# A change to a kernel

A Trainium2 kernel in Tile. Each change is traced through the code before it is run; then its result is given, and at the end why.

## The inputs

From the reference program:

~~~python
D_MODEL = 2048
BATCH = 1
SEQ = 256
DEPTH = 2
N_MIXERS = 2
N_MLSTM = (DEPTH + 1) // 2
N_GDN = DEPTH // 2
CHUNK = 64
EPS = 1e-6
ML_H = 4
ML_DV = D_MODEL // ML_H
ML_DQK = ML_DV // 2
GATE_SOFTCAP = 15.0
GK_H = 16
GV_H = 32
GD_K = 128
GD_V = 128
CONV_K = 4
MEM_LEN = 256
XA_H = 4
XA_DH = 128
D_FF = 4 * D_MODEL
ML_SPLITS = np.cumsum([ML_H * ML_DQK, ML_H * ML_DQK, ML_H * ML_DV, ML_H * ML_DV, ML_H]).tolist()
ML_IN = 2 * ML_H * ML_DQK + 2 * ML_H * ML_DV + 2 * ML_H
GDN_QKV = 2 * GK_H * GD_K + GV_H * GD_V
GDN_SPLITS = np.cumsum([GDN_QKV, GV_H * GD_V, GV_H]).tolist()
GDN_IN = GDN_QKV + GV_H * GD_V + 2 * GV_H
kernel_name = "hybrid_mlstm_gdn_memxattn_sandwich"
_drawn_inputs = setup_inputs
def setup_inputs(seed: int = 0) -> dict:
    key = jax.random.key(seed)
    ks = jax.random.split(key, 24)
    f32 = jnp.float32
    def nrm(k, shape, fan_in):
        return jax.random.normal(k, shape, f32) * (fan_in ** -0.5)
    def gain(k, shape):
        return 1.0 + 0.02 * jax.random.normal(k, shape, f32)
    dt = jnp.exp(jax.random.uniform(ks[20], (N_GDN, GV_H), f32) * (math.log(0.1) - math.log(0.001)) + math.log(0.001))
    return {
        "x": jax.random.normal(ks[0], (BATCH, SEQ, D_MODEL), f32),
        "mem": jax.random.normal(ks[1], (BATCH, MEM_LEN, D_MODEL), f32),
        "norm_g": gain(ks[2], (DEPTH, 6, D_MODEL)),
        "mem_norm_g": gain(ks[3], (D_MODEL,)),
        "w_mem_kv": nrm(ks[4], (D_MODEL, 2 * XA_H * XA_DH), D_MODEL),
        "w_xq": nrm(ks[5], (DEPTH, D_MODEL, XA_H * XA_DH), D_MODEL),
        "w_xo": nrm(ks[6], (DEPTH, XA_H * XA_DH, D_MODEL), XA_H * XA_DH),
        "w_up": nrm(ks[7], (DEPTH, D_MODEL, D_FF), D_MODEL),
        "w_down": nrm(ks[8], (DEPTH, D_FF, D_MODEL), D_FF),
        "mlstm_w_in": nrm(ks[9], (N_MLSTM, D_MODEL, ML_IN), D_MODEL),
        "mlstm_b_gates": jnp.concatenate([0.1 * jax.random.normal(ks[10], (N_MLSTM, ML_H), f32),
                                          3.0 + 3.0 * jax.random.uniform(ks[11], (N_MLSTM, ML_H), f32)], axis=-1),
        "mlstm_head_g": gain(ks[12], (N_MLSTM, ML_H * ML_DV)),
        "mlstm_w_out": nrm(ks[13], (N_MLSTM, ML_H * ML_DV, D_MODEL), ML_H * ML_DV),
        "gdn_w_in": nrm(ks[14], (N_GDN, D_MODEL, GDN_IN), D_MODEL),
        "gdn_conv_w": nrm(ks[15], (N_GDN, CONV_K, GDN_QKV), CONV_K),
        "gdn_a_log": jnp.log(jax.random.uniform(ks[16], (N_GDN, GV_H), f32, 1.0, 16.0)),
        "gdn_dt_bias": dt + jnp.log(-jnp.expm1(-dt)),
        "gdn_norm_g": gain(ks[17], (N_GDN, GD_V)),
        "gdn_w_out": nrm(ks[18], (N_GDN, GV_H * GD_V, D_MODEL), GV_H * GD_V),
    }
def setup_inputs(seed=0):
    import zlib
    import numpy as np
    out = dict(_drawn_inputs(seed))
    spreads = {}
    factors = {}
    for name, (base, spread) in spreads.items():
        noise = np.random.default_rng([zlib.crc32(name.encode()), seed]).standard_normal(out[name].shape)
        drawn = base * np.exp(spread * noise) if base else spread * noise
        out[name] = __import__('jax').numpy.asarray(drawn.astype(out[name].dtype))
    for name, factor in factors.items():
        out[name] = (out[name] * factor).astype(out[name].dtype)
    return out
~~~

## The kernel

This version passes the check below. Parts that the changes do not touch are left out, as marked.

~~~python
from contextlib import ExitStack
import concourse.bass as bass
from concourse import mybir
from concourse.masks import make_identity
from concourse._compat import with_exitstack
F32 = mybir.dt.float32
F32R = mybir.dt.float32r
AF = mybir.ActivationFunctionType
ALU = mybir.AluOpType
AX = mybir.AxisListType
PSUM = bass.MemoryType.PSUM
P = 128
T = 256
D = 2048
KB = D // P
UK = 4
UN = 512
EPS = 1e-6
ML_H, ML_DQK, ML_DV = 4, 256, 512
CAP = 15.0
GV_H, GK_H = 32, 16
GDN_QKV, GDN_Z = 8192, 4096
XA_H, XA_DH = 4, 128
D_FF = 8192
NQ = 8
FQ = D_FF // NQ
FK = FQ // P
FULL = (1, 2, 3, 4, 5)
URGENT = 200
COL_MEM, COL_HEAD, COL_GDN, COL_CONV = 192, 208, 224, 256
SOLVE_FROM = 6
class Weights:
    def __init__(self, tc, ctx, ahead, bufs):
        self.nc, self.tc = tc.nc, tc
        self.raw = ctx.enter_context(tc.tile_pool(name="wraw", bufs=bufs[0]))
        self.hi = ctx.enter_context(tc.tile_pool(name="whi", bufs=bufs[1]))
        self.lo = ctx.enter_context(tc.tile_pool(name="wlo", bufs=bufs[2]))
        self.plan, self.ready, self.ahead, self.done, self.taken = [], [], ahead, 0, 0
        self.first, self.splits, self.n_pair = 0, None, 0
    def add(self, key, w, k0, kn, n0, nn, tall=False):
        kk, un = (kn, P) if tall else (UK * P, UN)
        for n in range(n0, n0 + nn, un):
            w_n = min(un, n0 + nn - n)
            for k in range(k0, k0 + kn, kk):
                self.plan.append((key, w[k : min(k + kk, k0 + kn), n : n + w_n], None))
    def add_pair(self, key, w, k0, n0, parts, whole):
        src = w[k0 : k0 + 2 * P, n0 : n0 + 2 * UN]
        self.plan += [(key, src, (part, whole)) for part in parts]
    def begin_pair(self, key, src, part, whole):
        nc, i = self.nc, self.done
        nf = 4 if part else 3
        if part == 0:
            self.n_pair += 1
            if whole:
                raw = self.rawp.tile([P, UK, UN], F32, tag=f"xs{self.n_pair % 2}", name=f"rawp{i}")
                rows_ = [raw[:, 0:2, :], raw[:, 2:4, :]]
            else:
                rows_ = [self.raw.tile([P, 2, UN], F32, tag="raw", name=f"raw{i}_{r}") for r in range(2)]
# ... lines 59 to 61 left out
        (rows_, raw), sums = self.rows, self.sums
        hi, lo = [], []
        def split():
            ht = self.hi.tile([P, UK, UN], F32R, tag="hi", name=f"hi{i}")
            lt = self.lo.tile([P, UK, UN], F32R, tag="lo", name=f"lo{i}")
# ... lines 67 to 76 left out
            t = self.tsum.tile([P, UK, UN], F32, tag="tsum", name=f"tsum{i}")
# ... lines 78 to 93 left out
    def begin(self, place=None):
# ... lines 95 to 103 left out
        hi, lo, tiles, halves = [], [], [], []
        def take_tiles():
            if place:
                for j in range(kb):
                    for to, t in zip((hi, lo), place(j)):
                        to.append(t)
                return
            tiles.append(self.hi.tile([P, kb, un], F32R, tag="hi", name=f"hi{i}"))
            tiles.append(self.lo.tile([P, kb, un], F32R, tag="lo", name=f"lo{i}"))
            for to, t in zip((hi, lo), tiles):
                to += [t[:, j, :] for j in range(kb)]
        hb = kb // 2
        for k0 in range(0, kb, hb):
            raw = self.raw.tile([P, hb, un], F32, tag="raw", name=f"raw{i}_{k0}")
# ... lines 118 to 142 left out
    def prefetch(self, n):
        while self.done < min(len(self.plan), self.taken + n):
            for half in self.begin():
                with self.tc.high_priority(offset=self.first):
                    ins = half()
                if self.splits is not None and ins:
                    self.splits.append(ins[1])
    def take(self, key, ahead=None):
        self.prefetch(ahead or self.ahead)
        k, hi, lo, kb, n = self.ready[self.taken]
        assert k == key, (k, key)
        self.ready[self.taken] = None
        self.taken += 1
        return hi, lo, kb, n
@with_exitstack
def trunk(ctx: ExitStack, tc, x, mem, norm_g, mem_norm_g, w_mem_kv, w_xq, w_xo, w_up, w_down,
# ... lines 159 to 161 left out
    V, S, G, PE = nc.vector, nc.scalar, nc.gpsimd, nc.tensor
    const = ctx.enter_context(tc.tile_pool(name="const", bufs=1))
    ws = Weights(tc, ctx, ahead=3, bufs=(4, 3, 3))
    ws.rawp = const
    acts = ctx.enter_context(tc.tile_pool(name="acts", bufs=1))
    tmp = ctx.enter_context(tc.tile_pool(name="tmp", bufs=2))
    small = ctx.enter_context(tc.tile_pool(name="small", bufs=2))
    ps = ctx.enter_context(tc.tile_pool(name="ps", bufs=1, space=PSUM))
# ... lines 170 to 205 left out
    ident = const.tile([P, P], F32, name="ident")
    make_identity(nc, ident)
    ones = const.tile([P, P], F32, name="ones")
    G.memset(ones, 1.0)
    warm = const.tile([P, 1], F32, name="warm")
    eps_t = const.tile([P, 1], F32, name="eps_t")
    G.memset(eps_t, EPS)
    def mask(m, op, mult):
        G.memset(m, 1.0)
        G.affine_select(out=m, in_=m, compare_op=op, fill=0.0, base=0, pattern=[[mult, P]], channel_multiplier=-mult)
        return m
    masks, tri_gt = const.tile([P, 2, P], F32, name="masks"), const.tile([P, P], F32, name="tri_gt")
    tri_lt, tri_le = mask(masks[:, 0, :], ALU.is_gt, 1), mask(masks[:, 1, :], ALU.is_ge, 1)
    mask(tri_gt, ALU.is_gt, -1)
    def behind(ins, *others):
        for o in others:
            tc.add_manual_dep(ins.ins, o.ins.name, mybir.DependencyInfo(
                mybir.DependencyClass.NoSync, mybir.DependencyReason.DATA), reason="issue order")
    cols = const.tile([P, 512], F32, name="cols")
    rows = acts.tile([P, 4, P], F32, tag="h15", name="rows")
    mrows = small.tile([KB, P], F32, tag="mrows", bufs=1, name="mrows")
# ... lines 227 to 229 left out
    bg = const.tile([P, 8], F32, name="bg")
    d_ = nc.scalar.dma_start(mrows, mem_norm_g.rearrange("(k p) -> k p", p=P))
    warmed = S.sqrt(warm, ones[:, 0:1])
    behind(warmed, d_)
    def gain(l, s, kb):
        c = (l * 6 + s) * 16 + kb
        return cols[:, c : c + 1]
    def psum(name):
        return ps.tile([P, 512], F32, tag="ps", bufs=3, name=name)
    def acc(name):
        return ps.tile([P, 512], F32, tag="acc", bufs=5, name=name)
    def t256(name, bufs=4):
        return tmp.tile([P, T], F32, tag="t256", bufs=bufs, name=name)
    def feed(tok, c, h, gains, then=None, every=False):
        banks = [psum(f"ltp{kb}") for kb in range(c * 4, c * 4 + 4, 2)]
        for t in range(2):
# ... lines 246 to 249 left out
        for kb, p_ in zip(range(c * 4, c * 4 + 4, 2), banks):
            if then:
                then.pop(0)(v)
            for j in range(2):
                a, v = split_into(h[kb + j], p_[:, j * T : (j + 1) * T], gains(kb + j))
                avs.append((a, v))
        return avs if every else (a, v)
    class Rms:
        def __init__(self, name, n=4):
            self.ss, self.name, self.n = small.tile([P, 2, n], F32, tag=f"ss{n}{name}", name="ss" + name), name, n
        def add(self, src, t, c):
            if self.n == 4:
                junk = tmp.tile([P, 512], F32, tag="pair", bufs=3, name="junk")
            else:
                junk = acts.tile([P, 1024], F32, tag="y0", name="junk")
            return S.activation(junk, src, AF.Square, accum_out=self.ss[:, t, c : c + 1])
        def sums(self):
            r = small.tile([P, 2], F32, tag="s" + self.name, name="s" + self.name)
            V.tensor_reduce(r, self.ss, AX.X, ALU.add)
            return r
        def rstd(self):
            r = self.sums()
            rsqrt(r, r, 1.0 / D, eps_t)
            return r
    def split_into(dst, src, scale=None):
        if scale is None:
            a = S.copy(dst[:, 0:T], src)
            return a, V.tensor_tensor(dst[:, T:], src, dst[:, 0:T], ALU.subtract)
        a = S.activation(dst[:, 0:T], src, AF.Copy, scale=scale)
        return a, V.scalar_tensor_tensor(dst[:, T:], src, scale, dst[:, 0:T], ALU.mult, ALU.subtract)
    def add_square(sums, src, first, eng):
        if first:
            S.activation(sums, src, AF.Square)
        else:
            sq = t256("sq")
            S.activation(sq, src, AF.Square)
            eng.tensor_tensor(sums, sums, sq, ALU.add)
    def token_sums(parts, name):
        p_ = psum(name)
        for i, s_ in enumerate(parts):
            for t in range(2):
                PE.matmul(p_[:, 2 * t : 2 * t + 2], s_[:, t * P : (t + 1) * P], ones[:, 0:2], start=(i == 0 and t == 0),
                          stop=(i == len(parts) - 1), skip_group_check=True)
        return p_[:, 0:4:2]
    def rsqrt(dst, src, scale, bias):
        S.activation(dst, src, AF.Sqrt, bias=bias, scale=scale)
        V.reciprocal(dst, dst)
    def spread(dst, col0, col1):
        for t, c in enumerate((col0, col1)):
            PE.matmul(dst[:, t * P : (t + 1) * P], c.to_broadcast([P, P]), ident, start=True, stop=True)
    class Bank:
        def __init__(self, t, wide):
            self.t, self.wide = t, wide
    def extra_unit(tag, t0):
        def place(j):
            if not isinstance(tag, str):
                return [tag.tile([P, 384], F32R, name=f"xw{i}{j}") for i in range(2)]
            return [acts.tile([P, UN], F32R, tag=f"{tag}{t0 + 4 * i + j}", name=f"xw{tag}{i}{j}") for i in range(2)]
        return ws.begin(place)
# ... lines 309 to 389 left out
    def prod_few(key, srcs):
        hi, _, nk, n = ws.take(key)
        a = acc(key)
        for k in range(nk):
            PE.matmul(a[: 2 * n], hi[k][:, : 2 * n], srcs[k][:, :], start=(k == 0), stop=(k == nk - 1))
        d = join(Bank(a, True), key, 2 * n)
        two = small.tile([2 * n, n], F32, tag="two" + key, bufs=1, name="two" + key)
        V.tensor_tensor(two, ident[: 2 * n, 0:n], ident[: 2 * n, n : 2 * n], ALU.add)
        p_ = psum(key + "p")
        for t in range(2):
            PE.matmul(p_[:, t * n : (t + 1) * n], d[: 2 * n, t * P : (t + 1) * P], two, start=True, stop=True)
        return p_[:, 0 : 2 * n].rearrange("p (t n) -> p t n", t=2)
    def prod_tok(key, srcs, n_ch, evac, after=None, post=None, start=None, free=None, split=False):
        nk = len(srcs)
        steps = [(c, k) for c in range(n_ch) for k in range(0, nk, UK)]
        accs, units, end = {}, {}, [None]
        def fetch(i):
            c, k = steps[i]
            if k == 0:
                if start:
                    start(c)
                for t in range(2):
                    accs[c, t] = acc(f"{key}{c}_{t}")
            units[i] = ws.take(key, 2 if i == 0 and nk == UK else None)
        def run(i, t, j0=0, j1=UK):
            c, k = steps[i]
            hi, lo, kb, n = units[i]
            a = accs[c, t]
            for j in range(j0, j1):
                kk = k + j
                sh, sl = srcs[kk][:, t * P : (t + 1) * P], srcs[kk][:, T + t * P : T + (t + 1) * P]
                PE.matmul(a, sh, hi[j], start=(kk == 0), stop=False)
                PE.matmul(a, sh, lo[j], start=False, stop=False)
                end[0] = PE.matmul(a, sl, hi[j], start=False, stop=(kk == nk - 1))
        def done(i, t):
            c, k = steps[i]
            if k + UK == nk:
                evac(c, t, accs[c, t])
        pairs, i = [], 0
        while i < len(steps):
            two = i == len(steps) - 2 and (post or split)
            pairs.append((i, i + 1) if two else (i,))
            i += len(pairs[-1])
        for p_ in pairs:
            last = p_[-1] == len(steps) - 1
            for i in p_:
                fetch(i)
                if post and post.more and i == len(steps) - 4:
                    held = ws.begin()
# ... lines 439 to 462 left out
            if after:
                for i in p_:
                    after(steps[i][1] // UK)
        return end[0]
    def join(b, name, n=P, dst=None):
        a = b.t
# ... lines 469 to 479 left out
    def new_x():
        return [const.tile([P, D], F32, tag=f"xs{t}", name=f"xs{t}") for t in range(2)]
    xt, x_d = new_x(), tc.dram_tile([2, P, D], F32, name="x_d")
    class Chunk:
        def __init__(self, c):
            self.c = c
        def __getitem__(self, at):
            p, t, s_ = at
            lo = s_.start or 0
            hi = UN if s_.stop is None else s_.stop
            return xt[t][p, self.c * UN + lo : self.c * UN + hi]
    xk = [Chunk(c) for c in range(4)]
    def park(i):
        t, c = divmod(i, 2)
        x_ = xt[t][:, c * 1024 : (c + 1) * 1024]
        S.copy(x_[:1, 0:1], x_[:1, 0:1])
        nc.gpsimd.dma_start(x_d[t, :, c * 1024 : (c + 1) * 1024], x_)
    def unpark():
        xt[:] = new_x()
        for t in range(2):
            nc.gpsimd.dma_start(xt[t], x_d[t])
    def new_h(n=KB):
        return [acts.tile([P, 2 * T], F32R, tag=f"h{k}", name=f"h{k}") for k in range(n)]
    def new_u(n=KB):
        return [acts.tile([P, 2 * T], F32R, tag=f"u{k}", name=f"u{k}") for k in range(n)]
    def spread_sb(r, name):
        p_ = psum(name)
        spread(p_, r[:, 0:1], r[:, 1:2])
        b = acts.tile([P, T], F32, tag="rb", bufs=2, name="rb")
        S.copy(b, p_[:, 0:T])
        return b
    class Scales:
        def __init__(self, rstd, name):
            self.rstd, self.name, self.made = rstd, name, None
        def _make(self):
            if self.made is None:
                r = self.rstd()
                self.made = (r, spread_sb(r, self.name + "_rb"))
            return self.made
        tok = property(lambda self: self._make()[0])
        row = property(lambda self: self._make()[1])
    class Post:
        def __init__(self, l, s, nxt, bias=None, warm=False, early=False):
            self.l, self.s, self.nxt, self.bias, self.g, self.r = l, s, nxt, bias, {}, {}
            self.warm, self.added, self.last_a, self.last_v, self.first = warm, None, None, None, None
            self.y = [acts.tile([P, 2, 512], F32, tag=f"y{c}", name=f"y{c}") for c in range(4)]
            self.rms, self.pre, self.h = Rms("post"), {}, [None] * KB
            self.early, self.more, self.y3 = early, None, {}
            for ch in range(4 if early else 2):
                self.load_gain(ch)
        def load_gain(self, ch):
            if self.early:
                self.g[ch] = acts.tile([P, 512], F32, tag=f"u{12 + ch}", name=f"g{ch}")
            else:
                self.g[ch] = tmp.tile([P, 512], F32, tag="gain", name=f"g{ch}")
            src = norm_g[self.l : self.l + 1, self.s, ch * 512 : (ch + 1) * 512]
            (nc.gpsimd if self.early else nc.sync).dma_start(self.g[ch], src.to_broadcast([P, 512]))
        def add(self, ch, t, a, first):
            d = self.y[ch][:, t, :]
            return S.copy(d, a) if first else V.tensor_tensor(d, a, d, ALU.add)
        def take(self, ch, t, a, plus=False):
            d = self.y[ch][:, t, :]
            if plus:
                self.added = self.add(ch, t, a, False)
                a = d
            self.rms.add(a, t, ch)
            if ch == 0 and t == 0 and not self.warm:
                S.sqrt(warm, self.rms.ss[:, 0, 0:1])
            if ch == 2:
                p_ = self.pre[t] = small.tile([P, 1], F32, tag=f"pre{t}", name="pre")
                self.later(V.tensor_reduce(p_, self.rms.ss[:, t, 0:3], AX.X, ALU.add))
                V.scalar_tensor_tensor(p_, p_, 1.0 / D, self.bias[:, t : t + 1] if self.bias is not None else eps_t,
                                       ALU.mult, ALU.add)
            if ch == 3:
                r = self.r[t] = small.tile([P, 1], F32, tag=f"rpost{t}", name="rpost")
                S.activation(r, self.rms.ss[:, t, 3:4], AF.Sqrt, bias=self.pre[t], scale=1.0 / D)
                self.invert = lambda: V.reciprocal(r, r)
                if self.nxt and t == 0:
                    self.invert()
                if not self.nxt:
                    self.y3[t] = tmp.tile([P, 512], F32, tag="pair", bufs=3, name="y3")
                    V.tensor_tensor(self.y3[t], a, self.g[ch], ALU.mult)
                    self.invert()
                    return
                self.late = lambda: V.tensor_tensor(d, a, self.g[ch], ALU.mult)
                if self.nxt and t == 0:
                    self.residual(0, 0)
                    self.first = self.residual(1, 0)
                    self.late()
                return
            self.later(V.tensor_tensor(d, a, self.g[ch], ALU.mult))
            if t == 1 and ch < 2 and not self.early:
                self.load_gain(ch + 2)
        def later(self, ins):
            if self.first:
                behind(ins, self.first)
        def residual(self, ch, t):
            x_, y_ = xk[ch][:, t, :], self.y3[t] if ch == 3 and self.y3 else self.y[ch][:, t, :]
            return V.scalar_tensor_tensor(x_, y_, self.r[t], x_, ALU.mult, ALU.add)
        def act(self, ins):
            if self.last_a and ins is not self.last_a:
                behind(ins, self.last_a)
            self.last_a = ins
        def vec(self, ins):
            if self.last_v and ins is not self.last_v:
                behind(ins, self.last_v)
            self.last_v = ins
        def half(self, ch, t):
            banks = [psum(f"lth{ch}") for _ in range(2)]
            for i in (0, 2, 1, 3):
                PE.transpose(banks[i // 2][:, i % 2 * P : (i % 2 + 1) * P], xk[ch][:, t, i * P : (i + 1) * P], ident)
            for i in (0, 2, 1, 3):
                kb = ch * 4 + i
                if t == 0:
                    self.h[kb] = acts.tile([P, 2 * T], F32R, tag=f"h{kb}", name=f"h{kb}")
                g_, d, s_ = gain(*self.nxt, kb), self.h[kb], banks[i // 2][:, i % 2 * P : (i % 2 + 1) * P]
                self.act(S.activation(d[:, t * P : (t + 1) * P], s_, AF.Copy, scale=g_))
                self.vec(V.scalar_tensor_tensor(d[:, T + t * P : T + (t + 1) * P], s_, g_, d[:, t * P : (t + 1) * P],
                                                ALU.mult, ALU.subtract))
        def both(self, ch):
            self.h[ch * 4 : ch * 4 + 4] = [acts.tile([P, 2 * T], F32R, tag=f"h{kb}", name=f"h{kb}")
                                           for kb in range(ch * 4, ch * 4 + 4)]
            for a, v in feed(xk[ch], ch, self.h, lambda k: gain(*self.nxt, k), every=True):
                self.act(a)
                self.vec(v)
        def square(self, half, t):
            self.act(self.x_rms.add(xt[t][:, half * 1024 : (half + 1) * 1024], t, half))
        def split(self, half):
            self.order(*half(self.order))
        def order(self, a, v):
            self.act(a)
            self.vec(v)
        def ahead(self):
            self.half(0, 0)
        def advance(self):
            if self.added:
                self.vec(self.added)
            self.half(1, 0)
            self.x_rms = Rms("x", 2)
            return self
        def between(self, i):
# ... lines 621 to 639 left out
            else:
                if self.early:
                    self.split(self.units[0][1])
                self.both(3)
                if self.more:
                    self.square(1, 1)
                for half in self.units[0][2 if self.early else 1 :] + self.units[1][: 1 if self.more else 2]:
                    self.split(half)
                if not self.more:
# ... lines 649 to 653 left out
    kv = kv_stack.enter_context(tc.tile_pool(name="kv", bufs=1))
    kmT = kv.tile([P, XA_H, T], F32, name="kmT")
    vm = kv.tile([P, 2, 512], F32, name="vm")
    mtok = [acts.tile([P, 2, 512], F32, tag=f"y{c}", name=f"mtok{c}") for c in range(4)]
    mrms, xrms = Rms("mem"), Rms("x")
    def load(dst, src, c):
        return nc.sync.dma_start(dst[c], src[0, :, c * 512 : (c + 1) * 512].rearrange("(t p) d -> p t d", p=P))
    def squares(rms, tok, c, after):
        for t in range(2):
            behind(rms.add(tok[c][:, t, :], t, c), after)
# ... lines 664 to 675 left out
    def warm_up(n, other=None):
        for _ in range(n):
            m = PE.matmul(idle[:, 0:P], ident, ones, start=True, stop=True)
            if other:
                behind(m, other)
        return m
# ... lines 682 to 686 left out
    def columns(i0, i1):
        cps = psum("cps")
        for i in range(i0, i1):
            PE.transpose(cps[:, i * P : (i + 1) * P], rows[:, i, :], ident)
        V.tensor_copy(cols[:, i0 * P : i1 * P], cps[:, i0 * P : i1 * P])
    mh, h0 = new_u(), new_h(15)
    last = []
    def chain(a, v):
        if last:
            behind(a, last[0])
            behind(v, last[1])
        last[:] = a, v
    def load_x(c):
        behind(V.memset(xk[c][:1, 0, 0:1], 0.0), splits[2 * c + 5])
        for t in range(2):
            nc.sync.dma_start(xk[c][:, t, :], x[0, t * P : (t + 1) * P, c * 512 : (c + 1) * 512])
# ... lines 703 to 717 left out
    def next_chunk(u, other):
        if u == 3:
            return None
        if u:
            squares(mrms, mtok, u - 1, last[0])
        if u < 2:
            first.extend(ws.begin())
        return mem_chunk(u + 1, other)
# ... lines 726 to 733 left out
    h0 += [acts.tile([P, 2 * T], F32R, tag="h15", name="h15")]
    def x_chunk(c):
        a = feed(xk[c], c, h0, lambda k: gain(0, 0, k))[0]
        if c < 2:
            load_x(c + 2)
            squares(mrms, mtok, c + 2, a)
        else:
            squares(xrms, xk, c - 2, a)
    rm = []
    def ev_vm(c, t, a):
        if t == 0:
            rm.append(mrms.rstd())
        S.activation(vm[:, t, :], a, AF.Copy, scale=rm[0][:, t : t + 1])
# ... lines 747 to 754 left out
    def x_rest(c):
        if todo:
            k, t = todo.pop(0)
            xrms.add(xk[k][:, t, :], t, k)
    def mlstm(sc, h, rms, before):
        rs = Scales(rms.rstd, "ml")
        qk = [acts.tile([P, 2, T], F32, tag=f"u{f}", name=f"qk{f}") for f in range(8)]
        def ev_q(f, a):
            d = join(a, "q")
            V.scalar_tensor_tensor(qk[f][:, 0, :], d, ML_DQK ** -0.5, rs.row, ALU.mult, ALU.mult)
        def ev_k(f, a):
            d = join(a, "k")
            V.tensor_tensor(qk[f][:, 1, :], d, rs.row, ALU.mult)
        prod_feat("q", h, 8, ev_q, before=before)
        prod_feat("k", h, 8, ev_k)
        gz = small.tile([P, 2, 8], F32, tag="gz", name="gz")
# ... lines 771 to 773 left out
        th = small.tile([P, 2, 8], F32, tag="gz2", name="th")
        S.activation(th, gz, AF.Tanh, scale=1.0 / CAP)
        ig, e, u, um, lf = (small.tile([P, 2, 4], F32, tag=f"mg{i}", name=f"mg{i}") for i in range(5))
# ... lines 777 to 785 left out
        for hd in range(ML_H):
            l0 = sc.tile([P, T], F32, tag="l0", name="l0")
            l1 = sc.tile([P, P], F32, tag="l1", name="l1")
# ... lines 789 to 796 left out
            dm = sc.tile([P, 3, P], F32, tag="dm", name="dm")
            for blk, st in ((0, 0), (1, 1), (2, 0)):
                S.activation(dm[:, blk, :], ep[:, blk * P : (blk + 1) * P], AF.Exp, bias=ig[:, st, hd : hd + 1])
            for blk in range(2):
                V.tensor_tensor(dm[:, blk, :], dm[:, blk, :], tri_le, ALU.mult)
# ... lines 802 to 807 left out
            pm_ = sc.tile([P, 3, P], F32, tag="pm", bufs=4, name="pm")
# ... lines 809 to 816 left out
        rd = sc.tile([P, 8], F32, tag="rd", bufs=1, name="rd")
        nd = sc.tile([P, 8], F32, tag="nd", bufs=1, name="nd")
# ... lines 819 to 823 left out
        num = [acts.tile([P, 4, T], F32, tag=f"y{k}", name=f"num{k}") for k in range(4)]
        def head_out(hd):
            hs = sc.tile([P, T], F32, tag="hs", name="hs")
# ... lines 827 to 836 left out
            cb = sc.tile([P, 2], F32, tag="cb", name="cb")
# ... lines 838 to 848 left out
        def ev_v(c, t, a):
            if t == 0:
                vs[c] = sc.tile([P, 2, 512], F32, tag="v", name="v")
            S.activation(vs[c][:, t, :], a, AF.Copy, scale=rs.tok[:, t : t + 1])
            if t == 1:
                head_out(c)
        prod_tok("v", h, 4, ev_v)
        y = new_u()
        def ev_o(f, a):
            d = join(a, "o")
            V.tensor_tensor(d, d, rs.row, ALU.mult)
            S.activation(d, d, AF.Sigmoid)
            V.tensor_tensor(d, d, num[f // 4][:, f % 4, :], ALU.mult)
            split_into(y[f], d)
        prod_feat("o", h, KB, ev_o)
        return y, Post(0, 1, (0, 2))
    def out_proj(key, y, post, free, plus=False, more=None):
        post.more = more
        prod_tok(key, y, 4, lambda ch, t, a: post.take(ch, t, a, plus), post=post, free=free)
        return post.advance()
    def cross(sc, l, lead):
        h, rms = lead.h, lead.x_rms
        rs = small.tile([P, 2], F32, tag="rs", name="rs")
        kmT = sc.tile([P, XA_H, T], F32, bufs=1, name="kmT")
        nc.gpsimd.dma_start(kmT.rearrange("p h m -> p (h m)"), km_d)
        vm = sc.tile([P, 2, 512], F32, bufs=1, name="vm")
        nc.gpsimd.dma_start(vm.rearrange("p m d -> p (m d)"), vm_d)
        prs, sums, soft, then = [], [], [], {}
        def scales(c):
            if c == 3:
                rt = rms.rstd()
                V.tensor_scalar(rs, rt, XA_DH ** -0.5, None, ALU.mult)
                S.activation(warm, rt[:, 0:1], AF.Exp)
        def ev_q(f, b):
            qT = sc.tile([P, T], F32, tag="xq", name="xq")
# ... lines 884 to 888 left out
            mx = small.tile([P, 2], F32, tag="mx", name="mx")
            V.tensor_reduce(mx, sp.rearrange("p (t m) -> p t m", t=2), AX.X, ALU.max)
            V.scalar_tensor_tensor(mx, mx, -1.0, rs, ALU.mult, ALU.mult)
            pr = sc.tile([P, 2, T], F32, tag="pr", bufs=4, name="pr")
            sm = small.tile([P, 2], F32, tag="sm", name="sm")
            for t in range(2):
                a = S.activation(pr[:, t, :], sp[:, t * T : (t + 1) * T], AF.Exp, bias=mx[:, t : t + 1],
                                 scale=rs[:, t : t + 1], accum_out=sm[:, t : t + 1])
            sums.append(sm)
# ... lines 898 to 904 left out
        def attend(f):
            tp = psum("xt")
            for m in range(2):
                for t in range(2):
                    PE.transpose(tp[:, m * T + t * P : m * T + (t + 1) * P], prs[f][:, t, m * P : (m + 1) * P], ident)
            prT = sc.tile([P, 2, T], F32, tag="prT", name="prT")
            S.copy(prT, tp.rearrange("p (m t) -> p m t", m=2))
            op = psum("xop")
            for m in range(2):
                PE.matmul(op[:, 0:T], vm[:, m, f * P : (f + 1) * P], prT[:, m, :], start=(m == 0), stop=(m == 1))
            return split_into(o[f], op[:, 0:T])
# ... lines 916 to 921 left out
        attend(XA_H - 1)
        S.sqrt(warm, sums[-1][:, 0:1])
        return out_proj("xo", o, Post(l, 3, (l, 4), warm=True, early=True), (("h", 8), ("u", 4)))
    def mlp_bias(rms):
        s2 = small.tile([P, 2], F32, tag="s2", name="s2")
        V.tensor_scalar(s2, rms.sums(), 1.0 / D, EPS, ALU.mult, ALU.add)
        V.scalar_tensor_tensor(s2, s2, EPS, s2, ALU.mult, ALU.mult)
        return s2
    class Half:
        made, late = 0, []
        def __init__(self, mp, par, combine, by_dma=True):
            self.mp, self.combine, self.by_dma, self.forms = mp, combine, by_dma, []
            self.u = [acts.tile([P, 2 * T], F32R, tag=f"u{par * FK + k}", name=f"u{par * FK + k}") for k in range(FK)]
        def evac(self, f, b):
            if f % 4 == 0:
                self.full = self.mp.tile([P, 4, T], F32, tag="u32", bufs=2, name="u32")
            full, h_ = self.full[:, f % 4, :], t256("h_up")
            with tc.high_priority(offset=URGENT):
                S.copy(full, b.t[:, 0:T])
                a = S.copy(h_, b.t[:, T:])
            if self.by_dma:
                nc.gpsimd.dma_start(full, h_, accum_op=ALU.add)
                Half.flush(a)
            else:
                V.tensor_tensor(full, full, h_, ALU.add)
            Half.late.append((self, f, self.full))
            if not self.by_dma:
                Half.flush()
        @classmethod
        def flush(cls, other=None):
            for half, f, all_ in cls.late:
                full = all_[:, f % 4, :]
                a = S.activation(full, full, AF.Relu)
                if other:
                    behind(a, other)
                S.activation(full, full, AF.Square)
                split_into(half.u[f], full)
                if half.combine and f % 4 == 3:
                    half.combos(f // 4, all_)
            cls.late = []
        def combos(self, half, all_):
            a = all_.rearrange("p (j i) (t x) -> p j i t x", j=2, t=2)
            (a11, a21), (a12, a22) = ([a[:, :, i, t, :] for t in range(2)] for i in range(2))
            s_ = self.mp.tile([P, 4, 2, P], F32, tag="ssum", name="ssum")
            i = self.made % 3
            h_, l_ = (acts.tile([P, 4, 2, P], F32R, tag=f"y{2 + n}", name=f"s{n}") if i == 2 else
                      self.mp.tile([P, 4, 2, P], F32R, tag=f"s{n}{i}", name=f"s{n}") for n in range(2))
# ... lines 969 to 976 left out
        def form(self, i, j):
            h_, l_ = self.forms[j // 2]
            return h_[:, i, j % 2, :], l_[:, i, j % 2, :]
        def block(self, k, t):
            u = self.u[k]
            return u[:, t * P : (t + 1) * P], u[:, T + t * P : T + (t + 1) * P]
    def mlp(l, lead):
        mp_stack = ExitStack()
        mp = ws.tsum = mp_stack.enter_context(tc.tile_pool(name="mp", bufs=1))
        h = lead.h
        Half.made = 0
        cur = Half(mp, 0, True, False)
        prod_feat("up", h, FK, cur.evac, lead=lead)
        sums_d = tc.dram_tile([15, P, 512], F32, name="sums_d")
        post, kept = None, None
        written = set()
        def store(i, n, st):
            known = [k in written for k in range(i, i + n)]
            written.update(range(i, i + n))
            for k, m in ((0, n),) if len(set(known)) == 1 else ((k, 1) for k in range(n)):
                nc.gpsimd.dma_start(sums_d[i + k : i + k + m].rearrange("a p n -> p a n"), st[:, k : k + m, :],
                                    **(dict(accum_op=ALU.add) if known[k] else {}))
        def keep(i, tiles, tag=None):
            n = len(tiles)
            if tag:
                st = acts.tile([P, 2, 512], F32, tag=tag, name="kept")
            else:
                st = tmp.tile([P, 1, 512], F32, tag="pair", bufs=3, name="kept")
            for q, b in enumerate(tiles):
                S.copy(st[:, q, :], b)
            store(i, n, st)
        def keep_group(g, banks, part):
            if kept:
                for i in ((0, 1, 2), (3, 4, 5, 6))[part]:
                    V.tensor_tensor(kept[i], banks[i], kept[i], ALU.add)
            elif part == 0:
                keep(7 * g, banks[:2], "y0")
                keep(7 * g + 2, banks[2:3])
            else:
                keep(7 * g + 3, banks[3:5], "y1")
                keep(7 * g + 5, banks[5:6])
                keep(7 * g + 6, banks[6:7])
        def fetch(g):
            c11, c21, c12, m5 = (post.y[2 * g + ch][:, t, :] for ch in range(2) for t in range(2))
            m1, m6, m7 = (tmp.tile([P, 512], F32, tag="pair", bufs=3, name=f"m{i}") for i in range(3))
            k_ = [m1, c11, c12, m5, m6, m7, c21]
            for i, d in enumerate(k_):
                nc.gpsimd.dma_start(d, sums_d[7 * g + i])
            return k_
        def combine(k_):
            m1, c11, c12, m5, m6, m7, c21 = k_
            for d, a, b, op in ((m6, m6, m1, ALU.add), (m7, m7, m6, ALU.add), (c11, c11, m1, ALU.add),
                                (c12, c12, m6, ALU.add), (c12, c12, m5, ALU.add), (m5, m5, m7, ALU.add),
                                (c21, m7, c21, ALU.subtract)):
                V.tensor_tensor(d, a, b, op)
        def keep_plain(ch, t, a):
            st = tmp.tile([P, 1, 512], F32, tag="pair", bufs=3, name="kept")
            if (ch, t) == (0, 1):
                S.activation(st[:, 0, :], a, AF.Copy, scale=-1.0)
            else:
                S.copy(st[:, 0, :], a)
            i = {(0, 0): 8, (1, 0): 9, (0, 1): 13, (1, 1): 14}[ch, t]
            store(i, 1, st)
        for c in range(NQ - 1):
            nxt = Half(mp, (c + 1) % 2, c < NQ - 2)
            full, end = c in FULL, c == NQ - 2
            if end:
                post = Post(l, 5, (1, 0) if l == 0 else None)
                plain = fetch(1)
            for f in range(FK):
                hi, lo, nk, _ = ws.take("up")
                a = psum("up")
                for k in range(nk):
                    PE.matmul(a, hi[k], h[k][:, :], start=(k == 0), stop=False, skip_group_check=True)
                for k in range(nk):
                    PE.matmul(a[:, T:], lo[k], h[k][:, 0:T], start=False, stop=(k == nk - 1), skip_group_check=True)
                nxt.evac(f, Bank(a, True))
                if c == 0 and f in (1, 3, 4, 5):
                    park((1, 3, 4, 5).index(f))
                if end and f == 3:
                    combine(plain)
                    d = post.y[3][:, 1, :]
                    m = tmp.tile([P, 512], F32, tag="pair", bufs=3, name="m")
                    nc.gpsimd.dma_start(m, sums_d[14])
                    V.tensor_tensor(d, d, m, ALU.add)
                    kept = fetch(0)
                g, j, parts = (f // 4, f % 4, (0, 1)) if full else (0, f // 2, (f % 2,))
                if j == 0 and parts[0] == 0:
                    banks = [acc(f"m{i}") for i in range(5)] + [psum(f"m{i}") for i in range(5, 7)]
                for part in parts:
                    hi, lo, nf, _ = ws.take("down2")
                    if part == 0:
                        lhs = [cur.block(2 * j, 0), cur.block(2 * j + 1, 0), cur.form(3, j)]
                        to = (0, 1, 2)
                    else:
                        lhs = [cur.form(0, j), cur.form(1, j), cur.form(2, j), cur.block(2 * j + 1, 1)]
                        to = (3, 4, 5, 6)
                    for i in range(nf):
                        (sh, sl), a = lhs[i], banks[to[i]]
                        PE.matmul(a, sh, hi[i], start=(j == 0), stop=False)
                        PE.matmul(a, sh, lo[i], start=False, stop=False)
                        PE.matmul(a, sl, hi[i], start=False, stop=(j == FK // 2 - 1))
                    if j == FK // 2 - 1:
                        keep_group(g, banks, part)
            if end:
                combine(kept)
            if end:
                unpark()
            if not full:
                Half.flush()
                prod_tok("down", cur.u, 2, lambda ch, t, a: post.add(ch + 2, t, a, False) if end else
                         keep_plain(ch, t, a))
            cur = nxt
        mp_stack.close()
        u = cur.u
        post.bias = mlp_bias(lead.x_rms)
        if l == 0:
            return out_proj("down", u, post, (("h", 8), ("u", 0)), True)
        def last(ch, t, a):
            post.take(ch, t, a, True)
            if ch == 3:
                for i in range(4):
                    post.residual(i, t)
                    (nc.sync if i % 2 else nc.scalar).dma_start(out[0, t * P : (t + 1) * P, i * 512 : (i + 1) * 512],
                                                                xk[i][:, t, :])
        prod_tok("down", u, 4, last, split=True)
    def softplus(z, n):
        a, e, u, m, r = (acts.tile([P, 2, n], F32, tag=f"u{8 + i}", name="sp_" + nm) for i, nm in enumerate("aeumr"))
# ... lines 1105 to 1117 left out
    def gdn(g0, lead):
# ... lines 1119 to 1128 left out
        nrk = g0.tile([P, 2, GK_H], F32, name="nrk")
        bq = g0.tile([P, 2, GK_H], F32, name="bq")
        def conv(ch, a, dst):
            pad = gp.tile([P, 3 + T], F32, tag="pad", bufs=4, name="pad")
            G.memset(pad[:, 0:3], 0.0)
            d = join(a, "cv")
            padded.append(V.tensor_tensor(pad[:, 3:], d, rs.row, ALU.mult))
            w = [cols[:, COL_CONV + j * 64 + ch : COL_CONV + j * 64 + ch + 1] for j in range(4)]
            c = t256("cv")
            S.activation(c, pad[:, 3:], AF.Copy, scale=w[3])
            for j in range(3):
                V.scalar_tensor_tensor(c, pad[:, j : j + T], w[j], c, ALU.mult, ALU.add)
            S.activation(dst, c, AF.Silu)
        vts, padded, steps = {}, [], {3: 12, 4: 8, 5: 6, 6: 6}
        def prod_v(c):
            vts[c] = [acts.tile([P, 2, T], F32, tag=f"u{c % 2 * 2 + i}", name=f"vT{c}_{i}") for i in range(2)]
            return prod_tall("gv", h, 4, lambda f, a: conv(32 + c * 4 + f, a, vts[c][f // 2][:, f % 2, :]),
                             wide=c not in steps)
        def store_v(c):
            for t in range(2):
                vp = psum("vp")
                for f in range(4):
                    PE.transpose(vp[:, f * P : (f + 1) * P], vts[c][f // 2][:, f % 2, t * P : (t + 1) * P], ident)
                o_ = acts.tile([P, 512], F32, tag=f"u{14 + t}", name=f"v4_{c}_{t}")
                S.copy(o_, vp)
                nc.gpsimd.dma_start(v_d[c, :, t, :], o_)
        gp_stack = ExitStack()
        gp = gp_stack.enter_context(tc.tile_pool(name="gp", bufs=1))
        with tc.tile_pool(name="gd1", bufs=1) as sc:
            dtb = sc.tile([P, 32], F32, name="dtb")
            nc.scalar.dma_start(dtb, gdn_dt_bias[0:1].to_broadcast([P, 32]))
            na = sc.tile([P, 32], F32, name="na")
            nc.scalar.dma_start(na, gdn_a_log[0:1].to_broadcast([P, 32]))
            z = sc.tile([P, 2, 64], F32, name="ab_z")
            def gates():
# ... lines 1164 to 1168 left out
                lnb = sc.tile([P, 2, 32], F32, name="lnb")
                V.tensor_scalar(lnb, z[:, :, 0:32], -1.0, None, ALU.mult)
                g = sc.tile([P, 2, 32], F32, name="g")
# ... lines 1172 to 1178 left out
                cumr = acts.tile([32, 2 * P], F32, tag="u13", name="cumr")
                V.tensor_copy(cumr, p_[0:32, P : 3 * P])
                nc.gpsimd.dma_start(g_d, cumr)
                sufb = sc.tile([P, 32], F32, name="sufb")
                V.tensor_tensor(sufb, p_[:, 0:32], lnb[:, 0, :], ALU.add)
                cum = sc.tile([P, 2, 32], F32, name="cum")
                V.tensor_copy(cum, p_[:, 32:96].rearrange("p (t h) -> p t h", t=2))
                cml = sc.tile([P, 2, 32], F32, name="cml")
# ... lines 1187 to 1189 left out
            def load_rows(grp):
                rows_of[grp] = []
                for tt in range(2):
                    r_ = acts.tile([P, 4, P], F32, tag=f"u{8 + grp % 2 * 2 + tt}", name="grow")
                    src = g_d[grp * 4 : grp * 4 + 4, tt * P : (tt + 1) * P]
                    nc.gpsimd.dma_start(r_, src.unsqueeze(0).to_broadcast([P, 4, P]))
                    rows_of[grp].append(r_)
            def decays(grp):
                dm = [acts.tile([P, 2, 3, P], F32, tag=f"y{grp % 2 * 2 + i}", name="gdm") for i in range(2)]
# ... lines 1199 to 1212 left out
            def prod_q(c):
                def ev(f, a):
                    if f == 0:
                        qks[c] = [acts.tile([P, 2, T], F32, tag=f"u{(c % 2) * 4 + i}", name=f"gqk{c * 4 + i}")
                                  for i in range(4)]
                    conv(c * 4 + f, a, qks[c][f][:, 1, :])
                if c:
                    prod_tall("gq", h, 4, ev, wide=True)
                else:
                    prod_feat("gq", h, 4, ev, lead=lead)
                    behind(S.activation(na, na, AF.Exp), lead.last_a)
            def prod_k(c):
                prod_tall("gk", h, 4, lambda f, a: conv(16 + c * 4 + f, a, qks[c][f][:, 0, :]), wide=True)
            def norms(c):
                sp = psum("l2")
                for i in range(4):
                    sq = acts.tile([P, 2, T], F32, tag=f"u{12 + i % 2}", name="l2sq")
# ... lines 1230 to 1235 left out
                rk = sc.tile([P, 2, 4], F32, tag="rk", bufs=2, name="rk")
# ... lines 1237 to 1240 left out
            def pairs(grp):
                dm = decays(grp)
                at = g0.tile([P, 6, 4, P], F32, tag="at", name="at")
                for kh in range(2):
                    i = grp % 2 * 2 + kh
                    t_, rk = qks[grp // 2][i], rks[grp // 2]
                    gm = sc.tile([P, 2, 3, P], F32, tag="gm", bufs=2, name="gm")
# ... lines 1248 to 1267 left out
            def early_z(c):
                def ev(ch, t, a):
                    o_ = acts.tile([P, 512], F32, tag=f"u{14 + t}", name="zst")
                    S.activation(o_, a, AF.Silu, scale=rs.tok[:, t : t + 1])
                    nc.gpsimd.dma_start(z_d[c, :, t, :], o_)
                prod_tok("gz", h, 1, ev)
# ... lines 1274 to 1289 left out
            rkt = sc.tile([32, P], F32, name="rkt")
# ... lines 1291 to 1293 left out
        with tc.tile_pool(name="gd2", bufs=1) as sc:
            def solve():
                rki = sc.tile([P, 2, 1, 32], F32, name="rki")
                nc.gpsimd.dma_start(rki, rk_d.rearrange("r v (c i) -> (r v c) i", c=2))
                tm = sc.tile([P, 2, 32, 32], F32, name="tm")
                tn = [acts.tile([P, 32, 32], F32, tag=f"y{2 + i}", name="tnt") for i in range(2)]
                clear = G.memset(tm, 0.0)
                G.memset(tm.rearrange("p s c i -> p s (c i)")[:, :, 0:1024:33], 1.0)
                work = g0.tile([P, 2560], F32, tag="at", name="solve_w")
# ... lines 1303 to 1332 left out
        with tc.tile_pool(name="gd3", bufs=1) as sc:
            tfs = [sc.tile([P, 2, 4, P], F32, name=f"tf{i}") for i in range(2)]
            tns = [sc.tile([P, 2, 4, 64], F32, name=f"tn{i}") for i in range(2)]
# ... lines 1336 to 1338 left out
            ab = g0.tile([P, 6, 4, P], F32, tag="at", name="ab")
            half = [slice(c2 * 64, c2 * 64 + 64) for c2 in range(2)]
            vs, zss = {}, {}
            def load(grp):
                vs[grp] = sc.tile([P, 2, 512], F32, tag="vt", bufs=2, name="vt")
# ... lines 1344 to 1354 left out
            def load_ab(grp, i):
                if grp < GV_H // 4:
                    nc.gpsimd.dma_start(ab[:, i * 3 : i * 3 + 3], at_d[grp][:, i * 3 : i * 3 + 3])
            def load_z(grp):
                if 4 <= grp < GV_H // 4:
                    zss[grp] = sc.tile([P, 2, 512], F32, tag="zs", name="zs")
                    nc.gpsimd.dma_start(zss[grp], z_d[grp - 4])
            def together(m, first):
                if first:
                    behind(m, first)
                return first or m
            def core(grp, zs, ys):
# ... lines 1367 to 1407 left out
                na_ = tmp.tile([P, 512], F32, tag="pair", bufs=3, name="na")
# ... lines 1409 to 1435 left out
                ss = sc.tile([P, 2, 4], F32, tag="ss", bufs=2, name="ss")
                for tt in range(2):
# ... lines 1438 to 1443 left out
                    sq = tmp.tile([P, 4, P], F32, tag="pair", bufs=3, name="osq")
# ... lines 1445 to 1467 left out
            def gate(g4):
                zs = acts.tile([P, 2, 512], F32, tag=f"y{g4 % 2}", name="zs")
                prod_tok("gz", h, 1, lambda ch, t, a: S.activation(zs[:, t, :], a, AF.Silu, scale=rs.tok[:, t : t + 1]))
                return zs
# ... lines 1472 to 1481 left out
            def later(ch):
                core(4 + ch, zss.pop(4 + ch), y2[ch * 4 : ch * 4 + 4])
            post = Post(1, 1, (1, 2))
            prod_tok("g_out", y, 4, lambda ch, t, a: post.add(ch, t, a, True), start=later)
            return y2, post
    for l in range(2):
        if l == 0:
            with tc.tile_pool(name="ml", bufs=2) as sc:
                y, post = mlstm(sc, h0, xrms, x_rest)
        else:
            ws.first = 400
            with tc.tile_pool(name="g0", bufs=1) as g0:
                y, post = gdn(g0, lead)
            ws.first = 0
        with tc.tile_pool(name="wx", bufs=1) as wx:
            key, free = (("g_out", (("u", 8), ("u", 0))), ("m_out", (("h", 8), ("u", 0))))[l == 0]
            lead = out_proj(key, y, post, free, l == 1, wx)
            with tc.tile_pool(name="xa", bufs=2) as sc:
                lead = cross(sc, l, lead)
        lead = mlp(l, lead)
_INS = ["x", "mem", "norm_g", "mem_norm_g", "w_mem_kv", "w_xq", "w_xo", "w_up", "w_down", "mlstm_w_in",
        "mlstm_b_gates", "mlstm_head_g", "mlstm_w_out", "gdn_w_in", "gdn_conv_w", "gdn_a_log", "gdn_dt_bias",
        "gdn_norm_g", "gdn_w_out"]
def kernel(**inputs):
# ... lines 1506 to 1511 left out
    for name in _INS:
        a = np.ascontiguousarray(inputs[name])
        arrays[f"in_{name}"] = a
        args.append(nc.dram_tensor(f"in_{name}", a.shape, mybir.dt.from_np(a.dtype), kind="ExternalInput").ap())
    args.append(nc.dram_tensor("out_x", inputs["x"].shape, F32, kind="ExternalOutput").ap())
# ... lines 1517 to 1521 left out
~~~

## The check

Each version is built for the chip and then run in the instruction-level simulator with its race detector on. The run must end, and the outputs must be finite and agree with the reference within bounds. A version can fail by a data race, a semaphore race, a deadlock, NaN or inf, wrong values, a read of memory that it has not written, or a refusal by the build. The simulator fills memory that was never written with NaN and refuses most reads of bytes that still belong to an earlier tile. Tile gives a tile its slot at its first write; tiles of one tag take their slots in the order in which the code first writes them, while other ready work may be reordered; a deadlock over slots is found when the kernel is built.

## Change 1, to the kernel above

~~~diff
--- before.py
+++ after.py
@@ -519,13 +519,13 @@
         tok = property(lambda self: self._make()[0])
         row = property(lambda self: self._make()[1])
     class Post:
-        def __init__(self, l, s, nxt, bias=None, warm=False, early=False):
+        def __init__(self, l, s, nxt, bias=None, warm=False, early=False, gains=True):
             self.l, self.s, self.nxt, self.bias, self.g, self.r = l, s, nxt, bias, {}, {}
             self.warm, self.added, self.last_a, self.last_v, self.first = warm, None, None, None, None
             self.y = [acts.tile([P, 2, 512], F32, tag=f"y{c}", name=f"y{c}") for c in range(4)]
             self.rms, self.pre, self.h = Rms("post"), {}, [None] * KB
             self.early, self.more, self.y3 = early, None, {}
-            for ch in range(4 if early else 2):
+            for ch in range(4 if early else 2 if gains else 0):
                 self.load_gain(ch)
         def load_gain(self, ch):
             if self.early:
@@ -1018,7 +1018,11 @@
                 keep(7 * g + 6, banks[6:7])
         def fetch(g):
             c11, c21, c12, m5 = (post.y[2 * g + ch][:, t, :] for ch in range(2) for t in range(2))
-            m1, m6, m7 = (tmp.tile([P, 512], F32, tag="pair", bufs=3, name=f"m{i}") for i in range(3))
+            if g:
+                m1, m6, m7 = (tmp.tile([P, 512], F32, tag="pair", bufs=3, name=f"m{i}") for i in range(3))
+            else:
+                two = mp.tile([P, 2, 512], F32, tag="ssum", name="m16")
+                m1, m6, m7 = two[:, 0, :], two[:, 1, :], tmp.tile([P, 512], F32, tag="gain", name="m7")
             k_ = [m1, c11, c12, m5, m6, m7, c21]
             for i, d in enumerate(k_):
                 nc.gpsimd.dma_start(d, sums_d[7 * g + i])
@@ -1041,8 +1045,7 @@
             nxt = Half(mp, (c + 1) % 2, c < NQ - 2)
             full, end = c in FULL, c == NQ - 2
             if end:
-                post = Post(l, 5, (1, 0) if l == 0 else None)
-                plain = fetch(1)
+                post = Post(l, 5, (1, 0) if l == 0 else None, gains=False)
             for f in range(FK):
                 hi, lo, nk, _ = ws.take("up")
                 a = psum("up")
@@ -1053,13 +1056,14 @@
                 nxt.evac(f, Bank(a, True))
                 if c == 0 and f in (1, 3, 4, 5):
                     park((1, 3, 4, 5).index(f))
-                if end and f == 3:
+                if end and f == 0:
+                    plain, kept = fetch(1), fetch(0)
+                if end and f == 5:
                     combine(plain)
                     d = post.y[3][:, 1, :]
                     m = tmp.tile([P, 512], F32, tag="pair", bufs=3, name="m")
                     nc.gpsimd.dma_start(m, sums_d[14])
                     V.tensor_tensor(d, d, m, ALU.add)
-                    kept = fetch(0)
                 g, j, parts = (f // 4, f % 4, (0, 1)) if full else (0, f // 2, (f % 2,))
                 if j == 0 and parts[0] == 0:
                     banks = [acc(f"m{i}") for i in range(5)] + [psum(f"m{i}") for i in range(5, 7)]
@@ -1080,6 +1084,8 @@
                         keep_group(g, banks, part)
             if end:
                 combine(kept)
+                for ch in range(2):
+                    post.load_gain(ch)
             if end:
                 unpark()
             if not full:
~~~

### Trace

1. The diff, in order.
 - `Post.__init__` gains `gains=True`; the load loop becomes `range(4 if early else 2 if gains else 0)`. Tag "gain" in `tmp`.
 - `fetch(g)`: for g=1, m1, m6 and m7 stay in tag "pair" (bufs=3). For g=0, m1 and m6 become halves of one `mp` tile of tag "ssum" [P,2,512], and m7 a `tmp` tile of tag "gain" [P,512].
 - At c=6, `Post(l, 5, ..., gains=False)`; `plain = fetch(1)` leaves the loop head.
 - At f=0, `plain, kept = fetch(1), fetch(0)`; `combine(plain)` and the sums_d[14] add move from f=3 to f=5.
 - After `combine(kept)`, `load_gain(0)` and `load_gain(1)`. Tags y0 to y3 receive fetched data at new times. No PSUM bank changes.

2. The conditional parses as 4 if early, else (2 if gains else 0). Every other `Post(...)` call leaves `gains` at True, so `cross` still loads four gains into u12 to u15, and the mLSTM and gdn Posts load two. Only the mlp Post starts with an empty `self.g`. Who fills it? `load_gain(0)` and `load_gain(1)` run at the end of c=6. The first readers of `self.g[ch]` are in `take`, called from `out_proj("down", ...)` or from `last`, both after the c loop. `post.add` in the c=6 `prod_tok` does not touch `g`. Gains 2 and 3 still come from `take` at t == 1, ch < 2. The table is filled before each read.

3. Shapes of `fetch(0)`. `two[:, 0, :]` and `two[:, 1, :]` are [P,512] fp32, as is `sums_d[i]`. The existing ssum tile is [P,4,2,P], 1024 fp32 or 4096 bytes per partition; the new one is 2*512 = 1024 fp32. The "gain" tile has the same [P,512] shape as a gain. Neither tag grows, so no space is added. The operands are SBUF; DMA writes them from DRAM and VectorE reads them with at most one PSUM input (`banks[i]`), which the Trainium skill's PSUM page permits. All start at partition 0, so both SBUF inputs share a quadrant.

4. Tag ssum has one slot, since `mp` is opened with bufs=1. Does any `combos` ask for it while `two` is held? `two` lives from f=0 of c=6 to `combine(kept)`. At c=6, `nxt = Half(mp, 1, 6 < 6)` has combine False, so nxt makes no combos. There is still a late entry: c=5 is in FULL, so its end does not call `Half.flush()`, and f=7 of the half made at c=5 is still in `Half.late`. That half has combine 5 < 6, True. Its last combos therefore runs at c=6, f=0, inside `nxt.evac(f, Bank(a, True))`, where `Half.flush(a)` comes before the append. The new fetch is placed after that evac in the same trip, so the order of first writes is s_ of that combos, then `two`. The slot passes when the combos reads are finished. Had the new fetch been placed at the loop head, `two` would have come first and held ssum to the end of c=6, while that combos feeds `cur.form` for j=2,3; the placement at f=0 after evac avoids that cycle.

5. Can that last combos depend on something behind `two`? It needs `full`, whose accumulate DMA on gpsimd was traced in c=5, f=7, before the fetch DMAs. Its output tag depends on `made % 3`. The increment is among lines left out; with FK = 1024/128 = 8, each combining half has two combos, at f=3 and f=7. Halves 0 to 6 give up to 14 calls, and the last, counted once per call, is number 13, with 13 % 3 = 1, so it uses s01 and s11 in `mp`, not y2/y3. Whatever its index, it is now traced before the Post's first write to y2 and y3, an order easier than the old one, where `plain` was written first.

6. Tags y0 to y3. The Post tiles are declared at the head of c=6 but take slots at first write, which are the fetch DMAs at f=0. y0 and y1 were last used by `keep(7 * g, ..., "y0")` and `keep(7 * g + 3, ..., "y1")` at c=5, f=7 for g=1, and released after their store DMAs. At c=6, `kept` is true before any `keep_group`, so no further `keep` asks for y0 or y1. y2 and y3 were form tiles of combos number 11 (11 % 3 = 2), read by matmuls in c=5; those precede. No earlier reader needs anything issued after the fetch.

7. Is `sums_d` complete at f=0? Group 0 gets its last store at c=5, f=3; group 1 at c=5, f=7. In FULL, g = f // 4, j = 3 at f=3 and 7. keep_plain stores for 8, 9, 13 and 14 are at c=0. At c=6 `keep_plain` is replaced by `post.add`. So entries 0 to 13 are final before f=0. Queue order alone would not do: the Trainium skill's DMA page says a DMA reading what another wrote must wait for its completion semaphore. `sums_d` is a tile from `tc.dram_tile`, and Tile emits that wait for tracked RAW dependencies.

8. Tag pair, three slots. fetch(1) takes all three at f=0. The next taker in the text is `m` at f=5, traced after `combine(plain)`, which is the last reader of m1, m6 and m7. Between f=0 and f=5 nothing else takes a pair slot: `keep`, `keep_plain` and `Rms.add` with n=4 are not called there, since `keep_group` first runs at f=6 and there takes its kept branch. The old second fetch also wanted three pair slots; now it wants none.

9. Tag gain, two slots. m7 takes one at f=0; earlier gains belong to Posts whose takes are done. `load_gain(0)` takes the second, `load_gain(1)` the slot of m7 after `(c21, m7, c21, ALU.subtract)`, its last read. Might the sync DMA waiting on this block weights that `combine(kept)` needs? The combine depends on banks of f=6 and f=7, whose `ws.take("down2")` was traced before `load_gain`. Later weights may queue behind, but nothing in the combine needs them. The slot wait resolves.

10. Values. `kept` is [m1, c11, c12, m5, m6, m7, c21]; `keep_group` at f=6 adds banks 0 to 2 and at f=7 banks 3 to 6, one add each into the fetched sums, then `combine(kept)`. `keep_group` reads `kept` from the enclosing function, assigned at f=0 and not reset. For `plain`, moving the combine to f=5 leaves its arithmetic alone: nothing writes y[2] or y[3] until `post.add(ch + 2, ...)` in `prod_tok` after the f loop. The add of sums_d[14] lands on `post.y[3][:, 1, :]`, the m5 place, after `m5 += m7`. `combine` writes m6 in `two[:, 1, :]` from `two[:, 0, :]`; the halves do not overlap.

11. Gpsimd queue: after f=0 the accumulate DMAs of evac f=1..7 may stand behind fetch DMAs. The fetch waits (ssum reader, y slots, pair slots, gain slot, sums stores) are all on work traced earlier, so the queue drains. At layer 1 the same run repeats with a new `mp` and `sums_d`; `mp_stack.close()` comes after the last use of `two`.

12. Weighing. No fault was found. The riskiest access is the `two` tile in the single ssum slot; the flush inside `nxt.evac` at f=0 before the fetch, with combine False for the last half, closes it. The unseen lines of `combos` and the pair-weight path leave a small remainder. The forecast is a pass.

Verdict before the run: it passes the check (chance of passing: 91 in 100).

### Result

The version passed the check.

## Why change 1 passed

A near version deadlocked:

~~~text
DeadlockException: Deadlock detected!
Tile g1_10653 (needed by I-10654, InstDMACopy from kernel.py::536) is waiting for a slot of tag 'gain' of pool 'tmp' (bufs=2); all of that tag's slots are held by g0_10651, m7_10036.
Tile ssum_10096 (needed by I-10100, InstTensorTensor from kernel.py::971) is waiting for a slot of tag 'ssum' (without tag= or offset=, a tile's tag is its name) of pool 'mp' (bufs=1); all of that tag's slots are held by m16_10035.
Tile xs0_10655 (needed by I-10657, InstDMACopy from kernel.py::500) is waiting for a slot of tag 'xs0' (without tag= or offset=, a tile's tag is its name) of pool 'const' (bufs=1); all of that tag's slots are held by rawp243_10473.
[cut]
~~~

From that version to this one:

~~~diff
--- before.py
+++ after.py
@@ -1047,5 +1047,4 @@
             if end:
                 post = Post(l, 5, (1, 0) if l == 0 else None, gains=False)
-                plain, kept = fetch(1), fetch(0)
             for f in range(FK):
                 hi, lo, nk, _ = ws.take("up")
@@ -1058,4 +1057,6 @@
                 if c == 0 and f in (1, 3, 4, 5):
                     park((1, 3, 4, 5).index(f))
+                if end and f == 0:
+                    plain, kept = fetch(1), fetch(0)
                 if end and f == 5:
                     combine(plain)
~~~

The weakest place is tag "ssum" of `mp`, which has one slot. The half made at c=5 is still in `Half.late` at the end of c=5, because `if not full: Half.flush()` is skipped there. Its second `combos` therefore runs inside `nxt.evac(f, Bank(a, True))` at c=6, f=0, where `Half.flush(a)` is called. It needs ssum. `plain, kept = fetch(1), fetch(0)` now stands after that call under `if end and f == 0:`, so `combos` writes ssum first and `two` gets the slot afterwards. The half made at c=6 has `combine` False, so no later `combos` asks.

In the near version the fetches stood before the f loop. Its message shows `ssum_10096`, needed by an InstTensorTensor, waiting while `m16_10035` holds the only slot. That tile is read until `combine(kept)`, which needs the banks of j=3. Their matmuls read `cur.form` for j=2,3, which that `combos` makes: a cycle.

The waits on 'gain' (held by `g0_10651`, `m7_10036`) and 'xs0' are likely consequences.

The rule is the stated first-write slot order, confirmed by the message. The deadlock is found at build, so nothing of it reaches a chip.

The trace in hindsight. Step 4 decided it: it placed the pending `combos` at f=0 before the fetch and predicted the near version's cycle, which the message confirms for ssum. Recounted: 7 combining halves, 14 calls, and 13 % 3 = 1, as step 5 has it.

Step 10 is false where it says "nothing writes y[2] or y[3] until `post.add(ch + 2, ...)`": `combine(plain)` and the `sums_d[14]` add both write there at f=5. Those writes are intended, so its conclusion holds.

Step 5 rested on the left-out increment of `made`, but added an argument that does not need it. The pass settles, for the check, the doubts over the gain slots (step 9) and the gpsimd queue (step 11).

To carry over. When a change borrows a single-slot tag of another routine for long-lived tiles, find the last deferred use of that tag, such as a pending flush from the previous trip. Check that its first write comes before the borrower's whenever the borrower's release depends on its result.
